# A change to a kernel

A Trainium2 kernel in raw Bass. Each change is traced through the code before it is run; then its result is given, and at the end why.

## The inputs

From the reference program:

~~~python
D_MODEL = 1024
BATCH = 1
SEQ = 256
DEPTH = 1
DEC_BATCH = 1
DEC_SEQ = 64
PAST_LEN = 128
CHUNK = 64
LEFT_CHUNKS = 8
ATT_WINDOW = LEFT_CHUNKS * CHUNK
BAND = ATT_WINDOW + CHUNK
N_HEADS = 16
HEAD_DIM = 64
D_ATT = N_HEADS * HEAD_DIM
MAX_REL = 128
N_REL = 2 * MAX_REL + 1
D_CONV = D_MODEL
CONV_WIDTH = 31
N_EXPERTS = 32
TOP_K = 4
D_EXPERT = D_MODEL
SWIGLU_LIMIT = 7.0
SWIGLU_ALPHA = 1.702
MOE_BLOCK = 128
LN_EPS = 1e-5
NEG_INF = -1e30
DN_ALPHA = (2 * DEPTH) ** 0.25
DN_BETA = (8 * DEPTH) ** -0.25
C_IN = 3 * D_ATT + 2 * D_CONV + 2 * D_MODEL
SPLITS = (D_ATT, 2 * D_ATT, 3 * D_ATT, 3 * D_ATT + D_CONV, 3 * D_ATT + 2 * D_CONV,
          3 * D_ATT + 2 * D_CONV + D_MODEL)
kernel_name = 'streaming_band_attn_conformer_conv_moe'
~~~

The reference program's inputs, by name, type and shape:

~~~text
x_prompt: float32 [1, 256, 1024]
x_sample: float32 [1, 64, 1024]
cache_k: float32 [1, 1, 128, 16, 64]
cache_v: float32 [1, 1, 128, 16, 64]
state_conv: float32 [1, 1, 30, 1024]
w_in: float32 [1, 1024, 7168]
b_in: float32 [1, 7168]
rel_bias: float32 [1, 16, 257]
w_att_o: float32 [1, 1024, 1024]
w_dw: float32 [1, 31, 1024]
b_dw: float32 [1, 1024]
conv_ln_g: float32 [1, 1024]
conv_ln_b: float32 [1, 1024]
w_pw: float32 [1, 1024, 1024]
w_out: float32 [1, 1024, 1024]
b_out: float32 [1, 1024]
ln1_g: float32 [1, 1024]
ln1_b: float32 [1, 1024]
w_router: float32 [1, 1024, 32]
b_router: float32 [1, 32]
w_gate: float32 [1, 32, 1024, 1024]
b_gate: float32 [1, 32, 1024]
w_up: float32 [1, 32, 1024, 1024]
b_up: float32 [1, 32, 1024]
w_down: float32 [1, 32, 1024, 1024]
b_down: float32 [1, 32, 1024]
ln2_g: float32 [1, 1024]
ln2_b: float32 [1, 1024]
~~~

## The kernel

This version passes the check below. Parts that the changes do not touch are left out, as marked.

~~~python
from contextlib import ExitStack
import concourse.bass as bass
from concourse import mybir
ALU = mybir.AluOpType
ACT = mybir.ActivationFunctionType
AXX = mybir.AxisListType.X
F32 = mybir.dt.float32
BF16 = mybir.dt.bfloat16
F16 = mybir.dt.float16
I32 = mybir.dt.int32
U32 = mybir.dt.uint32
P = 128
D = 1024
KC = D // P
NP_, NS_ = 256, 64
T = NP_ + NS_
TT = [(0, 128), (128, 128), (256, 64)]
# ... lines 18 to 22 left out
UEXT = 384
US = HALO + NP_ + HALO
CONVN = NP_ + HALO + NS_
# ... lines 26 to 31 stand in the diff
ROUNDS = [1, 2, 4, 1, 3, 6, 3, 1, 2]
PASS = [31, 23, 11, 17, 26, 27, 12, 13, 28, 18, 8, 19, 30, 25, 16, 29, 14, 22, 21, 10, 15, 24, 20]
NR = len(PASS)
# ... lines 35 to 45 left out
def encoder_step(nc, x_prompt, x_sample, cache_k, cache_v, state_conv, w_in, b_in, rel_bias, w_att_o,
# ... lines 47 to 54 left out
    wg_v, wu_v, wd_v = (w[0].rearrange("e (p c) n -> e p c n", p=P) for w in (w_gate, w_up, w_down))
# ... lines 56 to 62 left out
    with ctx:
        WB = KC * D
        S0 = 6 * WB
        SB = ctx.enter_context(nc.sbuf_tensor("SB", [P, S0 + 8015], F32))
        PS = ctx.enter_context(nc.psum_tensor("PS", [P, 8, 512], F32))
        def view(off, *dims, rows=P):
            n = 1
            for d in dims:
                n *= d
            ap = SB[0:rows, off:off + n]
            if len(dims) == 2:
                ap = ap.rearrange("p (a b) -> p a b", a=dims[0])
            if len(dims) == 3:
                ap = ap.rearrange("p (a b c) -> p a b c", a=dims[0], b=dims[1])
            return ap
# ... lines 78 to 88 left out
        WG, WU, WD = (wbuf[2], wbuf[0]), (wbuf[1], wbuf[5]), (wbuf[4], wbuf[3])
        ring = [view(s * 4096, KC, 512) for s in range(2)]
# ... lines 91 to 102 left out
        probs = [view(2 * WB + 4096 + i * 1152, 1152) for i in range(2)]
        ck_tok = view(2 * WB + 6400, D)
        rb_sb = view(2 * WB, NREL, rows=H)
        rev_sb = view(2 * WB + NREL, REV, rows=H)
        xtok = view(3 * WB, 3, D)
# ... lines 108 to 115 stand in the diff
        gb = view(4 * WB + 5120, KC, T)
        xT = view(5 * WB, KC, T)
        mixT = xT
        ub = view(5 * WB + 2560, KC, T)
# ... lines 120 to 137 left out
        scat = view(M0 + 1024, T)
        bias = [view16(M0 + o, BF16, Q, 256, rows=96) for o in (1344, 2362)]
        ident = view(M0 + 1856, P)
        iota = view(M0 + 1984, E)
        gates = view(M0 + 2016, 3, E)
        rank = view(M0 + 2112, 3, E)
        low = slice(96, 128)
# ... lines 145 to 152 left out
        hot = view16(M0 + 2304, BF16, 2, rows=96)
        hot16 = SB[low, M0 + 2305:M0 + 2306].bitcast(F16)
# ... lines 155 to 157 left out
        eps_c = view(M0 + 2326, 1)
        gcol = view(M0 + 2327, 3)
        onehot = view(M0 + 2330, E)
        wr = view(M0 + 512, KC, E)
        br_bc = view(M0 + 256, E)
        sm = M0 + 1024
        stats = view(sm, 3, 12)
        mv = view(sm + 36, 3, 2)
        rstd = view(sm + 42, 3)
# ... lines 167 to 170 left out
        R0 = S0 + 2560
        lg = view(R0, 3, E)
        top8 = view(R0 + 96, 3, 8)
        idx8 = view(R0 + 120, 3, 8).bitcast(U32)
        idxf = view(R0 + 144, 3 * TOPK)
        e4 = view(R0 + 168, 3, 4)
        ssum = view(R0 + 180, 3)
        rs4 = view(R0 + 184, 3)
# ... lines 179 to 184 stand in the diff
        later = view(R0 + 2400, NV, rows=1)
        nth = view(R0 + 2448, NV, rows=1)
        stay_f = view(R0 + 2496, NR, rows=1)
        one_r = view(R0 + 752, NV, rows=1)
        starts = view(R0 + 800, NV + 2, rows=1)
# ... lines 190 to 202 left out
        def sem(name):
            if name not in sems:
                sems[name] = ctx.enter_context(nc.semaphore(name))
            return sems[name]
        def apart(eng):
            eng.wait_ge(sem("tables_done"), 1)
        def load_half(eng, buf, src, name, h):
            eng.dma_start(buf[:, 4 * h:4 * h + 4, :], src[:, 4 * h:4 * h + 4, :]).then_inc(sem(f"{name}_{h}"), 16)
        def load_halves(eng, buf, src, name, used=None, count=None):
            for h in range(2):
                if used is not None:
                    eng.wait_ge(sem(used[h]), count)
                load_half(eng, buf, src, name, h)
# ... lines 216 to 227 left out
        def _(sp):
# ... lines 229 to 231 left out
            for k in range(4):
                c = slice(2 * k, 2 * k + 2)
                sp.dma_start(ring[0][:, c, :], w_in_v[:, c, 3, 0, :]).then_inc(sem(f"piece{k}" if k < 3 else "ring0"), 16)
            sp.dma_start(ring[1], w_in_v[:, :, 3, 1, :]).then_inc(sem("ring1"), 16)
            sp.dma_start(ck_tok, ck_v).then_inc(sem("ck_in"), 16)
            sp.dma_start(cv_tok, cv_v).then_inc(sem("cv_in"), 16)
            sp.dma_start(bv_bc, b_in[:, 2 * D:3 * D].broadcast_to([P, D])).then_inc(sem("bv_in"), 16)
            sp.dma_start(bout_bc, b_out.broadcast_to([P, D])).then_inc(sem("bout_in"), 16)
# ... lines 240 to 244 left out
            def group(s, src, user, count):
                sp.wait_ge(sem(user), count)
                sp.dma_start(ring[s], src).then_inc(sem(f"ring{s}"), 16)
# ... lines 248 to 280 left out
            sp.dma_start(nvp_v, vtok[:, 0:2, :]).then_inc(sem("v_out"), 16)
            sp.dma_start(nvs_v[PAST - NS_:PAST], vtok[0:NS_, 2, :]).then_inc(sem("v_out"), 16)
# ... lines 283 to 285 left out
            load_halves(sp, WG[0], wg_v[0], "wg0")
            load_half(sp, WU[0], wu_v[0], "wu0", 0)
            sp.wait_ge(sem("o_mm"), PAIRS)
# ... lines 289 to 294 stand in the diff
                sp.dma_start(ln1b_half[r], ln1_b[:, c].broadcast_to([64, 512])).then_inc(sem("ln1_in"), 16)
            sp.dma_start(wr, rows(w_router)).then_inc(sem("wr_in"), 16)
            sp.dma_start(br_bc, b_router.broadcast_to([P, E])).then_inc(sem("wr_in"), 16)
            for s in range(2):
                group(s, w_out_v[:, :, s, :], "ao_mm", 4 * (s + 1))
            sp.wait_ge(sem("k_out"), 16 * 40)
            load_half(sp, WU[0], wu_v[0], "wu0", 1)
# ... lines 302 to 313 stand in the diff
                e = sp.value_load(order[0:1, visit], min_val=0, max_val=E - 1)
                load_halves(sp, WG[par], weights(wg_v, e), f"wg{par}", ["gate_half", "gate_done"], used)
                load_halves(sp, WU[par], weights(wu_v, e), f"wu{par}", ["up_half", "up_done"], used)
                load_halves(sp, WD[par], weights(wd_v, e), f"wd{par}", ["down_half", "down_done"], used)
# ... lines 318 to 327 left out
            sp.dma_start(WG[0][:, 0, :], ln2_g.broadcast_to([P, D])).then_inc(sem("ln2_in"), 16)
            sp.dma_start(WG[0][:, 1, :], ln2_b.broadcast_to([P, D])).then_inc(sem("ln2_in"), 16)
            for half in range(2):
                r = slice(64 * half, 64 * half + 64)
                for k, row in ((5, ln2_g), (6, ln2_b)):
                    sp.dma_start(WG[0][r, k, 0:512].rearrange("p (q m) -> p q m", q=Q),
                                 split(row)[:, :, half, :].broadcast_to([64, Q, P])).then_inc(sem("ln2_in"), 16)
            for tt in range(2):
                sp.wait_ge(sem(f"y{tt}_ready"), 1)
                sp.dma_start(y_prompt[0, P * tt:P * tt + P, :], WG[0][:, 2 + tt, :]).then_inc(sem("y_out"), 16)
            sp.wait_ge(sem("y2_ready"), 1)
            for half in range(2):
                sp.dma_start(split(y_sample[0])[:, :, half, :],
                             WG[0][64 * half:64 * half + 64, 4, 0:512].rearrange("p (q m) -> p q m", q=Q)).then_inc(sem("y_out"), 16)
# ... lines 342 to 345 left out
        def _(pool):
            n = [0]
            def link(ins):
                n[0] += 1
                ins.then_inc(sem("pool_chain"), 1)
# ... lines 351 to 357 stand in the diff
                               base=0, channel_multiplier=1).then_inc(sem("ident_ready"), 1)
            pool.memset(mean_w, 1.0 / D).then_inc(sem("consts"), 1)
            pool.memset(eps_c, EPS).then_inc(sem("consts"), 1)
            pool.memset(uext[:, :, 0:HALO], 0.0).then_inc(sem("uext_zero"), 1)
            pool.iota(iota, [[1, E]], base=0, channel_multiplier=0,
# ... lines 363 to 367 left out
            for g in range(Q):
                s = slice(32 * g, 32 * g + 32)
                pool.tensor_copy(onehot[s, :], ident[s, s]).then_inc(sem("onehot_ready"), 1)
# ... lines 371 to 373 left out
            for tt, (_, r) in enumerate(TT):
                link(pool.tensor_scalar(xtok[0:r, tt, :], xtok[0:r, tt, :], ALPHA, None, ALU.mult))
                pool.tensor_tensor(xtok[0:r, tt, :], xtok[0:r, tt, :], bout_bc[0:r], ALU.add).then_inc(sem("xr_ready"), 1)
# ... lines 377 to 407 left out
            pool.wait_ge(sem("plan_set"), 4 * NR + 2 * (NR - len(STAY)))
            pool.sem_inc(sem("plan_ready"), 1)
            pool.wait_ge(sem("rank_ready"), 1)
# ... lines 411 to 416 stand in the diff
                blocks = pool.value_load(nblk[0:1, bass.ds(k, 1)], min_val=1, max_val=MAXB)
                done = pool.value_load(base[0:1, bass.ds(k, 1)], min_val=0, max_val=MAXB - 1)
# ... lines 419 to 426 stand in the diff
                                       ALU.subtract).then_inc(sem("sel_diff"), 1)
                    pool.wait_ge(sem("sel_diff"), i + 1)
                    pool.wait_ge(sem("tables_done"), 1)
                    pool.tensor_tensor(sel, sel, slotbase[:, bass.ds(done + b, 1)].rearrange("p (a s) -> p a s", a=1).broadcast_to([P, 3, SLOTS]),
                                       ALU.subtract).then_inc(sem("sel_off"), 1)
# ... lines 432 to 443 stand in the diff
            pool.tensor_tensor(sel, sel, sel, ALU.subtract).then_inc(sem("sel_ready"), 1)
            pool.wait_ge(sem("ln2_in"), 96)
            pool.wait_ge(sem("unit2"), 1)
            pool.tensor_tensor(WG[0][:, 2, :], WG[0][:, 2, :], WG[0][:, 1, :], ALU.add).then_inc(sem("y0_ready"), 1)
        @block.scalar
        def _(act):
# ... lines 450 to 457 left out
            for c in range(1, KC, 2):
                act.wait_ge(sem("xT_mm"), c + 1)
                act.copy(xT[:, c, :], PS[:, c, 0:T]).then_inc(sem("xT_odd"), 1)
            act.wait_ge(sem("par_ready"), 1)
            def tile(i, s, t, dst, func, col):
                act.wait_ge(sem("proj_mm"), i * 8 + (s * 4 + t + 1))
                c = s * 4 + t
                act.activation(dst[:, bass.ds(c, 1), :].rearrange("p a n -> p (a n)"), PS[:, t, 0:T], func,
                               bias=parT[:, bass.ds(col + c, 1)]).then_inc(sem("proj_evac"), 1)
            for i, (dst, func, col) in enumerate([(ua, ACT.Identity, 24), (ub, ACT.Sigmoid, 32),
# ... lines 468 to 471 left out
                if i == 0:
                    for c in range(KC):
                        act.wait_ge(sem("proj_mm"), c + 1)
                        act.activation(dst[:, c, :], PS[:, c, 0:T], func, bias=parT[:, col + c:col + c + 1]).then_inc(sem("proj_evac"), 1)
# ... lines 476 to 493 left out
            act.activation(rstd_c, PS[:, 5, 0:T], ACT.Sqrt, bias=eps_c).then_inc(sem("std_c"), 1)
# ... lines 495 to 506 left out
            def evac_p(j):
# ... lines 508 to 514 left out
                act.copy(pt[0:64, 896:1024], PS[0:64, 4, 384:512]).then_inc(sem("pT_ready"), 1)
            def evac_o(j):
                act.wait_ge(sem("o_mm"), j + 1)
                act.copy(oT[:, j, :], PS[:, 5, 0:T]).then_inc(sem("o_ready"), 1)
            act.activation(rsum[:, 11:12], eps_c, ACT.Exp)
            exps(0)
            for j in range(PAIRS + 1):
# ... lines 522 to 526 left out
                    evac_p(j - 1)
                evac_o(j - 1)
# ... lines 529 to 551 stand in the diff
            act.copy(rankT, PS[0:E, 5, 0:T]).then_inc(sem("rankT_ready"), 1)
            act.wait_ge(sem("tables_done"), 1)
            total = act.value_load(tbl[0:1, NV:NV + 1], min_val=1, max_val=200)
            with act.Fori(0, total) as i:
                act.wait_ge(sem("gmin"), i + 1)
                act.wait_ge(sem("h_ready"), i + 1)
                act.activation(tin, PS[:, 0, 0:256], ACT.Sigmoid, scale=SW_ALPHA).then_inc(sem("sig"), 1)
                act.wait_ge(sem("down_done"), i + 1)
                act.copy(ysb, PS[:, 2, 256:512]).then_inc(sem("y_sb"), 1)
            for tt in range(3):
                act.wait_ge(sem("var2"), tt + 1)
                act.activation(rstd[:, tt:tt + 1], mv[:, tt, 1:2], ACT.Sqrt, bias=eps_c).then_inc(sem("std2"), 1)
                if tt == 0:
                    act.wait_ge(sem("scaled2"), 1)
                    act.wait_ge(sem("rstd2"), 1)
                    act.activation(WG[0][:, 2, :], WG[0][:, 2, :], ACT.Copy, scale=rstd[:, 0:1]).then_inc(sem("unit2"), 1)
        @block.vector
        def _(dve):
            n = [0]
            def link(ins):
                n[0] += 1
                ins.then_inc(sem("dve_chain"), 1)
                dve.wait_ge(sem("dve_chain"), n[0])
# ... lines 575 to 590 left out
            for c in range(KC):
                dve.wait_ge(sem("proj_evac"), 4 + 8 + c + 1)
                dve.tensor_tensor(uext[:, c, HALO:HALO + NP_], ua[:, c, 0:NP_], ub[:, c, 0:NP_], ALU.mult).then_inc(sem("u_ready"), 1)
                dve.tensor_tensor(uext[:, c, US:US + NS_], ua[:, c, NP_:T], ub[:, c, NP_:T], ALU.mult).then_inc(sem("u_ready"), 1)
            dve.wait_ge(sem("iota_ready"), 2)
            dve.wait_ge(sem("onehot_ready"), Q)
# ... lines 597 to 602 left out
            for c in range(KC):
                dve.tensor_scalar(yc[:, c, :], uext[:, c, 0:CONVN], dwT[:, c, 0:1], parT[:, 56 + c:57 + c],
                                  ALU.mult, ALU.add).then_inc(sem("conv"), 1)
            with dve.Fori(1, KW) as k:
                for c in range(KC):
                    dve.wait_ge(sem("conv"), k * KC + (c + 1 - KC))
                    dve.scalar_tensor_tensor(
                        yc[:, c, :], uext[:, c, bass.ds(k, CONVN)],
                        dwT[:, c, bass.ds(k, 1)], yc[:, c, :], ALU.mult, ALU.add).then_inc(sem("conv"), 1)
            dve.wait_ge(sem("conv"), KW * KC)
            dve.tensor_reduce(y_sum, yc.rearrange("p c n -> p n c"), AXX, ALU.add).then_inc(sem("y_summed"), 1)
# ... lines 614 to 631 left out
            dve.tensor_reduce(sq_sum, sq.rearrange("p c n -> p n c"), AXX, ALU.add).then_inc(sem("sq_summed"), 1)
# ... lines 633 to 641 left out
            dve.tensor_tensor(zc, zc, over_chunks(rstd_c, T), ALU.mult).then_inc(sem("z_norm"), 1)
# ... lines 643 to 681 left out
            for j in range(PAIRS):
                normalise(j)
                if j + 1 < PAIRS:
                    if j >= 1:
                        dve.wait_ge(sem("p_mm"), j)
# ... lines 687 to 784 stand in the diff
            dve.scalar_tensor_tensor(key, total_row, 64.0, tie, ALU.mult, ALU.subtract)
            link(dve.tensor_tensor(diag[:, 1, :], total_row, ident[0:E, 0:E], ALU.mult))
            dve.tensor_tensor(diag[:, 2, :], iota[0:E, 0:E], ident[0:E, 0:E], ALU.mult)
            link(dve.tensor_tensor(diag[:, 0, :], key, ident[0:E, 0:E], ALU.mult))
            link(dve.tensor_reduce(cols, diag, AXX, ALU.add))
            dve.tensor_scalar(over, slotbase[0:E, 0:MAXB], cols[:, 1:2], None, ALU.is_lt)
            link(dve.tensor_scalar(key, key, cols[:, 0:1], None, ALU.is_gt))
            dve.tensor_reduce(cols[:, 1:2], over, AXX, ALU.add)
# ... lines 793 to 798 stand in the diff
            dve.tensor_copy(order, PS[0:1, 6, 0:NV])
            dve.tensor_tensor(base, PS[0:1, 6, 128:128 + NV], nth, ALU.max)
# ... lines 801 to 805 left out
            dve.tensor_copy(tbl3[:, 0:NR], three).then_inc(sem("tables_done"), 1)
            dve.wait_ge(sem("tables_done"), 1)
            def turn_x():
                dve.transpose(xg, by_chunk(PS[:, 3, 0:256])).then_inc(sem("xg_ready"), 1)
# ... lines 810 to 816 stand in the diff
                    src = x_part(2, half).rearrange("p (q h m) -> p q h m", q=2, h=2)[:, :, h, :]
                    dst = yacc[64 * h:64 * h + 64, 2 * D + 256 * half:2 * D + 256 * half + 256].rearrange("p (q m) -> p q m", q=2)
                    ins = dve.tensor_scalar(dst, src, ALPHA, None, ALU.mult)
            link(ins)
            def add_tile(i, tt):
# ... lines 822 to 828 left out
                dve.scalar_tensor_tensor(y, ps, gcol[:, tt:tt + 1], y, ALU.mult, ALU.add).then_inc(sem("yadd"), 1)
            with dve.Fori(0, NV) as k:
                first = dve.value_load(tbl[0:1, bass.ds(k, 1)], min_val=0, max_val=200)
                blocks = dve.value_load(nblk[0:1, bass.ds(k, 1)], min_val=1, max_val=MAXB)
                done = dve.value_load(base[0:1, bass.ds(k, 1)], min_val=0, max_val=MAXB - 1)
                e = dve.value_load(order[0:1, bass.ds(k, 1)], min_val=0, max_val=E - 1)
                with dve.Fori(0, blocks) as b:
# ... lines 836 to 839 left out
                    dve.tensor_tensor(tin, tin, PS[:, 0, 0:256], ALU.mult).then_inc(sem("gsig"), 1)
# ... lines 841 to 843 left out
                    dve.wait_ge(sem("gsig"), i + 2)
                    dve.wait_ge(sem("upc"), i + 1)
                    dve.scalar_tensor_tensor(PS[:, 1, 0:256], PS[:, 1, 0:256], 1.0, tin, ALU.add, ALU.mult).then_inc(sem("h_ready"), 1)
                    add_tile(i, 1)
                    dve.wait_ge(sem("h_ready"), i + 2)
                    dve.transpose(hT, by_chunk(PS[:, 1, 0:256])).then_inc(sem("hT_ready"), 1)
                    dve.wait_ge(sem("gath_mm"), i + 3)
# ... lines 851 to 853 left out
                    dve.wait_ge(sem("tables_done"), 1)
                    dve.tensor_copy(gcol.rearrange("p (t a) -> p t a", a=1), gates[:, :, bass.ds(e, 1)]).then_inc(sem("gcol_set"), 1)
                    dve.wait_ge(sem("bc_mm"), i + 2)
                    dve.wait_ge(sem("tables_done"), 1)
                    dve.tensor_scalar(scat, PS[:, 0, 0:T], slotcol[:, bass.ds(done + b, 1)], None, ALU.is_equal).then_inc(sem("scat_ready"), 1)
                    dve.wait_ge(sem("gcol_set"), i + 1)
            total = dve.value_load(tbl[0:1, NV:NV + 1], min_val=1, max_val=200)
            def var2(tt):
# ... lines 862 to 865 left out
                dve.bn_aggr(mv[:, tt, :], stats[:, tt, :]).then_inc(sem("var2"), 1)
                dve.wait_ge(sem("var2"), tt + 1)
            def scaled2(tt):
                dve.scalar_tensor_tensor(WG[0][:, 2 + tt, :], yacc[:, D * tt:D * tt + D], mv[:, tt, 0:1], WG[0][:, 0, :],
                                         ALU.subtract, ALU.mult).then_inc(sem("scaled2"), 1)
            def rstd2(tt):
                dve.wait_ge(sem("std2"), tt + 1)
                dve.reciprocal(rstd[:, tt:tt + 1], rstd[:, tt:tt + 1]).then_inc(sem("rstd2"), 1)
# ... lines 874 to 877 left out
            dve.scalar_tensor_tensor(y1, PS[:, 0:4, 0:256], gcol[:, 1:2], y1, ALU.mult, ALU.add).then_inc(sem("yadd"), 1)
# ... lines 879 to 886 left out
            dve.wait_ge(sem("rstd2"), 2)
            dve.scalar_tensor_tensor(WG[0][:, 3, :], WG[0][:, 3, :], rstd[:, 1:2], WG[0][:, 1, :], ALU.mult, ALU.add).then_inc(sem("y1_ready"), 1)
# ... lines 889 to 895 stand in the diff
            dve.wait_ge(sem("rstd2"), 3)
            dve.scalar_tensor_tensor(v, v, rstd[:, 2:3], WG[0][:, 6, 0:512], ALU.mult, ALU.add).then_inc(sem("y2_ready"), 1)
        @block.tensor
        def _(pe):
# ... lines 900 to 919 left out
            def proj(i):
                for s in range(2):
                    pe.wait_ge(sem(f"ring{s}"), i * 16 + 16)
                    channels(s, lambda t: pe.wait_ge(sem("proj_evac"), i * 8 + (4 * s + t + 1)))
            for c in range(KC):
                if c % 2 == 0:
                    pe.wait_ge(sem(f"piece{c // 2}" if c < 6 else "ring0"), 16)
# ... lines 927 to 935 left out
            pe.wait_ge(sem("ring1"), 16)
# ... lines 937 to 964 left out
            def values(s, tt):
                t0, r = TT[tt]
# ... lines 967 to 976 left out
            pe.wait_ge(sem("ring0"), 16 * 7)
# ... lines 978 to 981 left out
            pe.wait_ge(sem("ring1"), 16 * 7)
# ... lines 983 to 1000 left out
            def pointwise(j, part):
                s, t = j // 4, j % 4
                if part == 0:
                    if t == 0:
                        pe.wait_ge(sem(f"ring{s}"), 16 * 8)
# ... lines 1006 to 1064 left out
            for t in range(KC):
                s = t // 4
                if t % 4 == 0:
                    pe.wait_ge(sem(f"ring{s}"), 16 * 9)
                if t >= 4:
                    pe.wait_ge(sem("mix_ready"), t - 3)
                for c in range(KC):
                    ins = pe.matmul(PS[:, t % 4, 0:T], ring[s][:, c, P * (t % 4):P * (t % 4) + P], oT[:, c, :],
                                    start=(c == 0), stop=(c == KC - 1))
# ... lines 1074 to 1094 stand in the diff
                    out = PS[:, 2 * tt + c // 4, P * (c % 4):P * (c % 4) + P] if tt < 2 else PS[:, 4 + 3 * (c // 4), 64 * (c % 4):64 * (c % 4) + 64]
                    ins = pe.transpose(out, src, ident[o:o + r, o:o + r])
                ins.then_inc(sem("x1T_mm"), 1)
            def logits(tt):
# ... lines 1099 to 1119 stand in the diff
                    r = TT[s][1]
                    for o in range(0, P, m):
# ... lines 1122 to 1142 stand in the diff
            pe.matmul(PS[0:1, 6, 64:64 + NV], ident[0:1, 0:1], less, start=False, stop=True)
            pe.matmul(PS[0:1, 6, 128:128 + NV], cols[:, 1:2], at_visit, start=True, stop=False)
            pe.matmul(PS[0:1, 6, 128:128 + NV], ident[0:1, 0:1], later, start=False, stop=True).then_inc(sem("order_mm"), 1)
            def gather(sel):
# ... lines 1147 to 1152 left out
                ins.then_inc(sem("gath_mm"), 1)
            def gate_or_up(bank, buf, loaded, count, which, half, done, hot_count=None):
                for c in range(KC):
                    if c % 4 == 0:
                        pe.wait_ge(sem(f"{loaded}_{c // 4}"), count)
                    if c == 4 and hot_count is not None:
                        pe.wait_ge(sem("hot_ready"), hot_count)
# ... lines 1160 to 1162 left out
                    if c == KC // 2 - 1:
                        ins.then_inc(sem(half), 1)
# ... lines 1165 to 1167 left out
                ins.then_inc(sem(done), 1)
            def combine(i, tt, bank=4):
                for h in range(2 if tt == 2 else 1):
                    for q in range(Q):
                        r = slice(32 * q, 32 * q + 32)
                        if tt < 2:
                            ins = pe.matmul(PS[:, bank + q, 0:256], scat[r, P * tt:P * tt + P], ysb[r, :], start=True, stop=True)
                        else:
                            ins = pe.matmul(PS[64 * h:64 * h + 64, bank + q, 0:P], scat[r, NP_:T], ysb[r, P * h:P * h + P],
                                            start=True, stop=True)
# ... lines 1178 to 1183 stand in the diff
            pe.wait_ge(sem("rankT_ready"), 1)
            with pe.Fori(0, NR) as q:
                held = pe.value_load(stay_in[0:1, bass.ds(q, 1)], min_val=16, max_val=16 * len(STAY))
                three = pe.value_load(tbl3[0:1, bass.ds(q, 1)], min_val=0, max_val=200 * 65793)
                starts = [three & 255, (three >> 8) & 255, three >> 16]
                for par in range(2):
                    loaded = held if par == 0 else q * 16 + 16
                    with pe.Fori(starts[par], starts[par + 1]) as i:
                        pe.wait_ge(sem("xg_ready"), i + 1)
                        pe.wait_ge(sem("gsig"), i + 1)
                        pe.wait_ge(sem("scat_ready"), i + 1)
# ... lines 1195 to 1200 stand in the diff
                        pe.wait_ge(sem("yadd"), i * 3 + 4)
                        combine(i, 1)
                        pe.wait_ge(sem("sel_ready"), i + 3)
                        gather(sel)
                        pe.wait_ge(sem("gsig"), i + 2)
                        pe.matmul(PS[:, 0, 0:T], hot16[:, 0:1].broadcast_to([E, P]), rankT, start=True, stop=True).then_inc(sem("bc_mm"), 1)
                        pe.wait_ge(sem("yadd"), i * 3 + 5)
                        combine(i, 2)
                        pe.wait_ge(sem("hT_ready"), i + 2)
                        for ck in range(KC):
                            if ck % 4 == 0:
                                pe.wait_ge(sem(f"wd{par}_{ck // 4}"), loaded)
# ... lines 1213 to 1219 left out
            pe.wait_ge(sem("y_sb"), total + 1)
            pe.wait_ge(sem("scat_ready"), total + 1)
            pe.wait_ge(sem("yadd"), total * 3 + 3)
            combine(total, 0)
            pe.wait_ge(sem("h_ready"), total + 1)
            pe.wait_ge(sem("hT_ready"), total + 1)
# ... lines 1226 to 1250 left out
~~~

## The check

Each version is built for the chip and then run in the instruction-level simulator with its race detector on. The run must end, and the outputs must be finite and agree with the reference within bounds. A version can fail by a data race, a semaphore race, a deadlock, NaN or inf, wrong values, a read of memory that it has not written, or a refusal by the build. The simulator fills memory that was never written with NaN and refuses most reads of bytes that still belong to an earlier tile.

## Change 1, to the kernel above

~~~diff
--- before.py
+++ after.py
@@ -26,6 +26,9 @@
 E = 32
 TOPK = 4
 SLOTS = 32
+LOGIT_BANK = [5, 6, 0]
+NORM_PLACE = [2, 3, 1]
+TURN_PLACE = [1, 3, 2]
 Q = P // SLOTS
 MAXB = T // SLOTS
 STAY = [0, 9, 2, 7, 4, 1, 3, 5, 6]
@@ -108,8 +111,10 @@
         vtok = view(3 * WB + 3072, 3, D)
         cv_tok = view(3 * WB + 6144, D)
         ckT = view(3 * WB + 7168, KC, P)
-        x1T = view(3 * WB + 3072, KC, T)
-        ln1g_half, ln1b_half = (view(3 * WB + 6144 + i * 512, 512) for i in range(2))
+        mixo = view(3 * WB + 3072, KC, T)
+        x1T = view(3 * WB + 5632, KC, T)
+        ln1g_half = view(3 * WB + 2 * D + 512, 512)
+        ln1b_half = view(S0 + 2 * D, 512)
         ua = view(4 * WB, KC, T)
         zc = ua
         ga = view(4 * WB + 2560, KC, T)
@@ -179,6 +184,7 @@
         ntop = view(R0 + 188, 3)
         term = view(R0 + 192, 3, TOPK, E)
         chosen = view16(R0 + 576, BF16, 3, E)
+        pick = view(R0 + 640, 2, E)
         sel0 = view(R0 + 2208, 3, SLOTS)
         above_at = view(R0 + 2304, NV, rows=E)
         less = view(R0 + 2352, NV, rows=1)
@@ -289,6 +295,7 @@
             sp.wait_ge(sem("bias_ready"), 1)
             sp.dma_start(ln1g_bc, ln1_g.broadcast_to([P, D])).then_inc(sem("ln1_in"), 16)
             sp.dma_start(ln1b_bc, ln1_b.broadcast_to([P, D])).then_inc(sem("ln1_in"), 16)
+            sp.wait_ge(sem("xr2_ready"), 1)
             for half in range(2):
                 r, c = slice(64 * half, 64 * half + 64), slice(512 * half, 512 * half + 512)
                 sp.dma_start(ln1g_half[r], ln1_g[:, c].broadcast_to([64, 512])).then_inc(sem("ln1_in"), 16)
@@ -302,12 +309,16 @@
             load_half(sp, WU[1], wu_v[1], "wu1", 1)
             sp.wait_ge(sem("mix_ready"), KC)
             load_halves(sp, WD[0], wd_v[0], "wd0")
+            load_half(sp, WU[1], wu_v[1], "wu1", 0)
+            sp.wait_ge(sem("out_mm"), 1)
+            load_half(sp, WG[1], wg_v[1], "wg1", 0)
             sp.wait_ge(sem("out_mm"), 3)
-            load_halves(sp, WG[1], wg_v[1], "wg1")
-            load_half(sp, WU[1], wu_v[1], "wu1", 0)
+            load_half(sp, WG[1], wg_v[1], "wg1", 1)
             sp.wait_ge(sem("v_out"), 32)
-            sp.wait_ge(sem("logit_mm"), 2)
-            load_halves(sp, WD[1], wd_v[1], "wd1")
+            sp.wait_ge(sem("x1_ready"), 3)
+            load_half(sp, WD[1], wd_v[1], "wd1", 0)
+            sp.wait_ge(sem("logit_mm"), 3)
+            load_half(sp, WD[1], wd_v[1], "wd1", 1)
             sp.wait_ge(sem("tables_done"), 1)
             def expert(par, after, visit):
                 used = sp.value_load(tbl[0:1, after], min_val=1, max_val=200)
@@ -351,7 +362,7 @@
                 pool.wait_ge(sem("pool_chain"), n[0])
             pool.sem_inc(sem("proj_evac"), 4)
             pool.sem_inc(sem("yadd"), 3)
-            for name in ("gsig", "h_ready", "y_sb", "hT_ready", "bc_mm", "gath_mm", "sel_ready"):
+            for name in ("gsig", "scat_ready", "h_ready", "y_sb", "hT_ready", "bc_mm", "gath_mm", "sel_ready"):
                 pool.sem_inc(sem(name), 1)
             link(pool.memset(ident, 0.0))
             pool.affine_select(ident, ident, pattern=[[-1, P]], compare_op=ALU.not_equal, fill=1.0,
@@ -411,6 +422,7 @@
             link(pool.tensor_tensor(sel0, rank[:, :, 0:1].broadcast_to([P, 3, SLOTS]),
                                     iota.rearrange("p (a s) -> p a s", a=1).broadcast_to([P, 3, SLOTS]), ALU.subtract))
             pool.tensor_scalar(sel0, sel0, 0.0, None, ALU.is_equal).then_inc(sem("sel0_ready"), 1)
+            pool.wait_ge(sem("sel0_ready"), 1)
             pool.wait_ge(sem("tables_done"), 1)
             with pool.Fori(0, NV) as k:
                 first = pool.value_load(tbl[0:1, bass.ds(k, 1)], min_val=0, max_val=200)
@@ -419,8 +431,13 @@
                 e = pool.value_load(order[0:1, bass.ds(k, 1)], min_val=0, max_val=E - 1)
                 with pool.Fori(0, blocks) as b:
                     i = first + b
+                    pool.wait_ge(sem("bc_mm"), i + 1)
+                    pool.wait_ge(sem("sel_ready"), i + 1)
+                    pool.wait_ge(sem("tables_done"), 1)
+                    pool.tensor_copy(hot[:, 0:1], onehot[0:96, bass.ds(e, 1)]).then_inc(sem("hot_ready"), 1)
+                    pool.tensor_copy(hot16[:, 0:1], onehot[low, bass.ds(e, 1)]).then_inc(sem("hot_ready"), 1)
+                    pool.wait_ge(sem("hot_ready"), i * 2 + 2)
                     pool.wait_ge(sem("gath_mm"), i + 1)
-                    pool.wait_ge(sem("sel_ready"), i + 1)
                     pool.wait_ge(sem("tables_done"), 1)
                     pool.tensor_tensor(sel, rank[:, :, bass.ds(e, 1)].broadcast_to([P, 3, SLOTS]),
                                        iota.rearrange("p (a s) -> p a s", a=1).broadcast_to([P, 3, SLOTS]),
@@ -432,12 +449,6 @@
                     pool.wait_ge(sem("tables_done"), 1)
                     pool.wait_ge(sem("sel_off"), i + 1)
                     pool.tensor_scalar(sel, sel, 0.0, None, ALU.is_equal).then_inc(sem("sel_ready"), 1)
-                    pool.wait_ge(sem("bc_mm"), i + 1)
-                    pool.wait_ge(sem("sel_ready"), i + 2)
-                    pool.wait_ge(sem("tables_done"), 1)
-                    pool.tensor_copy(hot[:, 0:1], onehot[0:96, bass.ds(e, 1)]).then_inc(sem("hot_ready"), 1)
-                    pool.tensor_copy(hot16[:, 0:1], onehot[low, bass.ds(e, 1)]).then_inc(sem("hot_ready"), 1)
-                    pool.wait_ge(sem("hot_ready"), i * 2 + 2)
             total = pool.value_load(tbl[0:1, NV:NV + 1], min_val=1, max_val=200)
             pool.wait_ge(sem("gath_mm"), total + 1)
             pool.wait_ge(sem("sel_ready"), total + 1)
@@ -529,23 +540,26 @@
                 if j + 1 < PAIRS:
                     exps(j + 1)
             def std1(tt):
-                r = P
-                act.wait_ge(sem("var1"), tt + 1)
-                act.activation(rstd[0:r, tt:tt + 1], mv[0:r, tt, 1:2], ACT.Sqrt, bias=eps_c[0:r]).then_inc(sem("std1"), 1)
+                act.wait_ge(sem("var1"), NORM_PLACE[tt])
+                act.activation(rstd[:, tt:tt + 1], mv[:, tt, 1:2], ACT.Sqrt, bias=eps_c).then_inc(sem("std1"), 1)
             def turned_x1(tt):
-                act.wait_ge(sem("x1T_mm"), tt + 1)
+                act.wait_ge(sem("x1T_mm"), TURN_PLACE[tt])
                 act.copy(x1T[:, :, P * tt:P * tt + P], PS[:, 2 * tt:2 * tt + 2, :].rearrange("p b (c n) -> p (b c) n", c=4))\
                    .then_inc(sem("x1T_a"), 1)
             act.wait_ge(sem("xr_ready"), 3)
             act.copy(xtok[64:128, 2, 0:512], xtok[0:64, 2, 512:D]).then_inc(sem("xr2_ready"), 1)
             act.wait_ge(sem("v_out"), 32)
+            std1(2)
             std1(0)
+            turned_x1(0)
             std1(1)
-            turned_x1(0)
+            act.wait_ge(sem("x1T_mm"), TURN_PLACE[2])
+            for half in range(2):
+                ins = act.copy(x1T[:, 4 * half:4 * half + 4, NP_:T], PS[:, 4 + 3 * half, 0:256].rearrange("p (c n) -> p c n", c=4))
+            ins.then_inc(sem("x1T_a"), 1)
             turned_x1(1)
-            std1(2)
-            for tt in range(3):
-                act.wait_ge(sem("top_ready"), 1 + tt // 2)
+            for tt in (0, 2, 1):
+                act.wait_ge(sem("top_ready"), TURN_PLACE[tt])
                 act.activation(e4[:, tt, :], top8[:, tt, 0:4], ACT.Exp, bias=ntop[:, tt:tt + 1],
                                accum_out=ssum[:, tt:tt + 1]).then_inc(sem("e4_ready"), 1)
             act.wait_ge(sem("rankT_mm"), 1)
@@ -687,98 +701,80 @@
                     score(j + 1)
                 dve.wait_ge(sem("pw_mm"), j + 1)
                 dve.tensor_tensor(mixT[:, j, :], PS[:, 6 + j % 2, 0:T], gb[:, j, :], ALU.mult).then_inc(sem("pw_evac"), 1)
+            dve.wait_ge(sem("v_out"), 32)
             for t in range(KC):
                 dve.wait_ge(sem("ao_mm"), t + 1)
                 ins = dve.tensor_tensor(ga[:, t, :], PS[:, t % 4, 0:T], ga[:, t, :], ALU.mult)
                 link(ins)
-                dve.tensor_tensor(mixT[:, t, :], mixT[:, t, :], ga[:, t, :], ALU.add).then_inc(sem("mix_ready"), 1)
+                dve.tensor_tensor(mixo[:, t, :], mixT[:, t, :], ga[:, t, :], ALU.add).then_inc(sem("mix_ready"), 1)
             dve.wait_ge(sem("xr_ready"), 3)
             dve.wait_ge(sem("xr2_ready"), 1)
             def unit(tt, n):
-                dve.wait_ge(sem("std1"), tt + 1)
+                dve.wait_ge(sem("std1"), NORM_PLACE[tt])
                 link(dve.reciprocal(rstd[:, tt:tt + 1], rstd[:, tt:tt + 1]))
             def norm1(tt):
                 v = xtok[:, tt, :]
                 w = v.rearrange("p (s n) -> p s n", s=2)
-                dve.wait_ge(sem("out_mm"), tt + 1)
+                dve.wait_ge(sem("out_mm"), NORM_PLACE[tt])
                 dve.tensor_tensor(w, w, PS[:, 2 * tt:2 * tt + 2, :], ALU.add).then_inc(sem("x1_pre"), 1)
-                dve.wait_ge(sem("x1_pre"), tt + 1)
+                dve.wait_ge(sem("x1_pre"), NORM_PLACE[tt])
                 for s in range(2):
                     ins = dve.bn_stats(stats[:, tt, 6 * s:6 * s + 6], v[:, 512 * s:512 * s + 512])
                 link(ins)
                 dve.bn_aggr(mv[:, tt, :], stats[:, tt, :]).then_inc(sem("var1"), 1)
-                dve.wait_ge(sem("var1"), tt + 1)
-                dve.wait_ge(sem("ln1_in"), 96)
+                dve.wait_ge(sem("var1"), NORM_PLACE[tt])
                 dve.scalar_tensor_tensor(v, v, mv[:, tt, 0:1], ln1g_bc, ALU.subtract, ALU.mult)
                 unit(tt, P)
                 dve.scalar_tensor_tensor(xs[:, D * tt:D * tt + D], v, rstd[:, tt:tt + 1], ln1b_bc, ALU.mult, ALU.add)\
                    .then_inc(sem("x1_ready"), 1)
-            def halves_aggregated(done):
+            def halves_aggregated(done, count):
                 link(dve.tensor_copy(stats[0:64, 2, 6:12], stats[64:128, 2, 0:6]))
                 link(dve.bn_aggr(mv[0:64, 2, :], stats[0:64, 2, :]))
                 dve.tensor_copy(mv[64:128, 2, :], mv[0:64, 2, :]).then_inc(sem(done), 1)
-                dve.wait_ge(sem(done), 3)
+                dve.wait_ge(sem(done), count)
             def norm1_small():
                 v = xtok[:, 2, 0:512]
-                dve.wait_ge(sem("out_mm"), 3)
+                dve.wait_ge(sem("out_mm"), NORM_PLACE[2])
                 dve.tensor_tensor(v, v, PS[:, 4, :], ALU.add).then_inc(sem("x1_pre"), 1)
-                dve.wait_ge(sem("x1_pre"), 3)
+                dve.wait_ge(sem("x1_pre"), NORM_PLACE[2])
                 link(dve.bn_stats(stats[:, 2, 0:6], v))
-                halves_aggregated("var1")
+                halves_aggregated("var1", NORM_PLACE[2])
+                dve.wait_ge(sem("ln1_in"), 96)
                 dve.scalar_tensor_tensor(v, v, mv[:, 2, 0:1], ln1g_half, ALU.subtract, ALU.mult)
                 unit(2, P)
                 dve.scalar_tensor_tensor(xs[:, 2 * D:2560], v, rstd[:, 2:3], ln1b_half, ALU.mult, ALU.add).then_inc(sem("x1_ready"), 1)
+            def picked(tt):
+                dve.wait_ge(sem("logit_mm"), TURN_PLACE[tt])
+                link(dve.tensor_tensor(lg[:, tt, :], PS[:, LOGIT_BANK[tt], 0:E], br_bc, ALU.add))
+                link(dve.max(top8[:, tt, :], lg[:, tt, :]))
+                dve.tensor_scalar(ntop[:, tt:tt + 1], top8[:, tt, 0:1], -1.0, None, ALU.mult).then_inc(sem("top_ready"), 1)
+                link(dve.max_index(idx8[:, tt, :], top8[:, tt, :], lg[:, tt, :]))
+                at = slice(TOPK * tt, TOPK * tt + TOPK)
+                link(dve.tensor_copy(idxf[:, at], idx8[:, tt, 0:TOPK]))
+                link(dve.tensor_tensor(term[:, tt, :, :], iota.rearrange("p (a e) -> p a e", a=1).broadcast_to([P, TOPK, E]),
+                                       idxf[:, at].rearrange("p (k a) -> p k a", a=1).broadcast_to([P, TOPK, E]), ALU.is_equal))
+                link(dve.tensor_tensor(pick, term[:, tt, 0:2, :], term[:, tt, 2:4, :], ALU.add))
+                dve.tensor_tensor(chosen[:, tt, :], pick[:, 0, :], pick[:, 1, :], ALU.add).then_inc(sem("chosen_ready"), 1)
+                dve.wait_ge(sem("chosen_ready"), TURN_PLACE[tt])
+            norm1_small()
             for tt in range(2):
                 norm1(tt)
-            norm1_small()
             dve.wait_ge(sem("x1_ready"), 3)
             dve.wait_ge(sem("wr_in"), 32)
-            def largest(tiles, bank):
-                n = tiles.stop - tiles.start
-                link(dve.tensor_tensor(lg[:, tiles, :], PS[:, bank, 0:n * E].rearrange("p (t e) -> p t e", t=n),
-                                       br_bc.rearrange("p (a e) -> p a e", a=1).broadcast_to([P, n, E]), ALU.add))
-                for tt in range(tiles.start, tiles.stop):
-                    ins = dve.max(top8[:, tt, :], lg[:, tt, :])
-                link(ins)
-                dve.tensor_scalar(ntop[:, tiles], top8[:, tiles, 0], -1.0, None, ALU.mult).then_inc(sem("top_ready"), 1)
-            def shares(tiles):
-                n = tiles.stop - tiles.start
-                for tt in range(tiles.start, tiles.stop):
-                    ins = dve.max_index(idx8[:, tt, :], top8[:, tt, :], lg[:, tt, :])
-                link(ins)
-                at = slice(TOPK * tiles.start, TOPK * tiles.stop)
-                link(dve.tensor_copy(idxf[:, at].rearrange("p (t k) -> p t k", t=n), idx8[:, tiles, 0:TOPK]))
-                def by_expert(v):
-                    return v.rearrange("p (k a) -> p k a", a=1).broadcast_to([P, n * TOPK, E])
-                terms = term[:, tiles, :, :].rearrange("p t k e -> p (t k) e")
-                link(dve.tensor_tensor(terms, iota.rearrange("p (a e) -> p a e", a=1).broadcast_to([P, n * TOPK, E]),
-                                       by_expert(idxf[:, at]), ALU.is_equal))
-                dve.wait_ge(sem("e4_ready"), tiles.stop)
-                link(dve.reciprocal(rs4[:, tiles], ssum[:, tiles]))
-                link(dve.tensor_tensor(e4[:, tiles, :], e4[:, tiles, :],
-                                       rs4[:, tiles].rearrange("p (t a) -> p t a", a=1).broadcast_to([P, n, TOPK]), ALU.mult))
-                link(dve.tensor_tensor(terms, terms, by_expert(e4[:, tiles, :].rearrange("p t k -> p (t k)")), ALU.mult))
-                link(dve.tensor_tensor(term[:, tiles, 0:2, :], term[:, tiles, 0:2, :], term[:, tiles, 2:4, :], ALU.add))
-                link(dve.tensor_tensor(gates[:, tiles, :], term[:, tiles, 0, :], term[:, tiles, 1, :], ALU.add))
-                dve.tensor_scalar(chosen[:, tiles, :], gates[:, tiles, :], 0.0, None, ALU.is_gt).then_inc(sem("chosen_ready"), 1)
-            dve.wait_ge(sem("v_out"), 32)
-            dve.wait_ge(sem("x1T_mm"), 3)
-            for half in range(2):
-                ins = dve.tensor_copy(x1T[:, 4 * half:4 * half + 4, NP_:T], PS[:, 4 + 3 * half, 0:256].rearrange("p (c n) -> p c n", c=4))
-            ins.then_inc(sem("x1T_d"), 1)
-            dve.wait_ge(sem("logit_mm"), 1)
-            largest(slice(0, 2), 5)
-            shares(slice(0, 2))
+            picked(0)
             link(dve.tensor_copy(tie, iota[0:E, 0:E]))
             link(dve.memset(tie[:, 0:1], -1e6))
             link(dve.memset(tie[:, 1:2], 1e6))
             link(dve.memset(one_r, 1.0))
             link(dve.memset(starts, 0.0))
-            dve.wait_ge(sem("logit_mm"), 2)
-            largest(slice(2, 3), 6)
-            shares(slice(2, 3))
+            picked(2)
+            picked(1)
+            dve.wait_ge(sem("e4_ready"), 3)
+            link(dve.reciprocal(rs4, ssum))
+            link(dve.tensor_tensor(e4, e4, rs4.rearrange("p (t a) -> p t a", a=1).broadcast_to([P, 3, TOPK]), ALU.mult))
+            terms = term.rearrange("p t k e -> p (t k) e")
+            link(dve.tensor_tensor(terms, terms, e4.rearrange("p t (k a) -> p (t k) a", a=1).broadcast_to([P, 3 * TOPK, E]), ALU.mult))
             dve.wait_ge(sem("rank_mm"), 1)
-            dve.wait_ge(sem("chosen_ready"), 2)
             link(dve.tensor_tensor(rank, PS[:, 7, 0:3 * E].rearrange("p (t e) -> p t e", t=3), chosen, ALU.mult))
             dve.tensor_scalar(rank, rank, -1.0, None, ALU.add).then_inc(sem("rank_ready"), 1)
             total_row = PS[0:E, 7, 3 * E:4 * E]
@@ -793,6 +789,8 @@
             link(dve.tensor_reduce(above, key, AXX, ALU.add))
             dve.wait_ge(sem("plan_ready"), 1)
             dve.tensor_scalar(at_visit, above_at, above, None, ALU.is_equal).then_inc(sem("at_visit_ready"), 1)
+            link(dve.tensor_tensor(term[:, :, 0:2, :], term[:, :, 0:2, :], term[:, :, 2:4, :], ALU.add))
+            dve.tensor_tensor(gates, term[:, :, 0, :], term[:, :, 1, :], ALU.add).then_inc(sem("gates_ready"), 1)
             dve.wait_ge(sem("order_mm"), 1)
             link(dve.tensor_scalar(groups, PS[0:1, 6, 64:64 + NV], 1.0, None, ALU.max))
             link(dve.tensor_tensor_scan(starts[:, 1:NV + 1], one_r, groups, 0.0, ALU.mult, ALU.add))
@@ -810,7 +808,7 @@
             dve.wait_ge(sem("gath_mm"), 2)
             turn_x()
             dve.wait_ge(sem("gT_mm"), 1)
-            dve.tensor_copy(scat, PS[:, 4, 0:T]).then_inc(sem("scat_ready"), 1)
+            dve.tensor_copy(scat, PS[:, 4, 0:T]).then_inc(sem("first_scat"), 1)
             dve.tensor_scalar(yacc[:, 0:2 * D], xs[:, 0:2 * D], ALPHA, None, ALU.mult)
             for half in range(2):
                 for h in range(2):
@@ -889,7 +887,7 @@
             y2 = yacc[:, 2 * D:2 * D + 512]
             dve.wait_ge(sem("yadd"), total * 3 + 6)
             link(dve.bn_stats(stats[:, 2, 0:6], y2))
-            halves_aggregated("var2")
+            halves_aggregated("var2", 3)
             v = WG[0][:, 4, 0:512]
             link(dve.scalar_tensor_tensor(v, y2, mv[:, 2, 0:1], WG[0][:, 5, 0:512], ALU.subtract, ALU.mult))
             rstd2(2)
@@ -1074,21 +1072,24 @@
                 ins.then_inc(sem("ao_mm"), 1)
             pe.wait_ge(sem("pw_evac"), PAIRS)
             pe.wait_ge(sem("mix_ready"), KC)
-            for s in range(2):
-                pe.wait_ge(sem(f"ring{s}"), 16 * 10)
-                for tt in range(2):
-                    for c in range(KC):
-                        ins = pe.matmul(PS[:, 2 * tt + s, :], mixT[:, c, P * tt:P * tt + P], ring[s][:, c, :],
-                                        start=(c == 0), stop=(c == KC - 1))
-                    if s == 1:
-                        ins.then_inc(sem("out_mm"), 1)
+            def out_tile(s, tt):
+                for c in range(KC):
+                    ins = pe.matmul(PS[:, 2 * tt + s, :], mixo[:, c, P * tt:P * tt + P], ring[s][:, c, :],
+                                    start=(c == 0), stop=(c == KC - 1))
+                return ins
+            pe.wait_ge(sem("ring0"), 16 * 10)
+            out_tile(0, 0)
+            out_tile(0, 1)
+            pe.wait_ge(sem("ring1"), 16 * 10)
             for c in range(KC):
                 for s in range(2):
-                    ins = pe.matmul(PS[64 * s:64 * s + 64, 4, :], mixT[:, c, NP_:T], ring[s][:, c, :], start=(c == 0), stop=(c == KC - 1))
+                    ins = pe.matmul(PS[64 * s:64 * s + 64, 4, :], mixo[:, c, NP_:T], ring[s][:, c, :], start=(c == 0), stop=(c == KC - 1))
             ins.then_inc(sem("out_mm"), 1)
+            out_tile(1, 0).then_inc(sem("out_mm"), 1)
+            out_tile(1, 1).then_inc(sem("out_mm"), 1)
             def turn_x1(tt):
                 r = TT[tt][1]
-                pe.wait_ge(sem("x1_ready"), tt + 1)
+                pe.wait_ge(sem("x1_ready"), NORM_PLACE[tt])
                 for c in range(KC):
                     src = x_part(tt, c // 4)[:, P * (c % 4):P * (c % 4) + P]
                     o = 64 * (c // 4) if tt == 2 else 0
@@ -1099,21 +1100,28 @@
                 t0, r = TT[tt]
                 for c in range(KC):
                     for o in range(0, P, r):
-                        ins = pe.matmul(PS[o:o + r, 5 + tt // 2, E * (tt % 2):E * (tt % 2) + E], x1T[:, c, t0:t0 + r], wr[:, c, :],
+                        ins = pe.matmul(PS[o:o + r, LOGIT_BANK[tt], 0:E], x1T[:, c, t0:t0 + r], wr[:, c, :],
                                         start=(c == 0), stop=(c == KC - 1))
                 return ins
+            def keep_clock(times, bank=1):
+                for _ in range(times):
+                    pe.matmul(PS[:, bank, 0:KC * E], ident, wr.rearrange("p c e -> p (c e)"), start=True, stop=True)
             turn_x1(0)
+            turn_x1(2)
+            pe.wait_ge(sem("wr_in"), 32)
+            keep_clock(1, 6)
+            pe.wait_ge(sem("x1T_a"), TURN_PLACE[0])
+            logits(0).then_inc(sem("logit_mm"), 1)
+            keep_clock(2)
+            pe.wait_ge(sem("x1T_a"), TURN_PLACE[2])
+            logits(2).then_inc(sem("logit_mm"), 1)
+            keep_clock(2)
             turn_x1(1)
-            pe.wait_ge(sem("wr_in"), 32)
-            pe.wait_ge(sem("x1T_a"), 1)
-            logits(0)
-            turn_x1(2)
-            pe.wait_ge(sem("x1T_a"), 2)
+            keep_clock(2)
+            pe.wait_ge(sem("x1T_a"), TURN_PLACE[1])
             logits(1).then_inc(sem("logit_mm"), 1)
-            pe.wait_ge(sem("x1T_d"), 1)
-            logits(2).then_inc(sem("logit_mm"), 1)
+            keep_clock(4)
             pe.wait_ge(sem("tri_ready"), 2)
-            pe.wait_ge(sem("chosen_ready"), 1)
             def ranked(out, tt):
                 m = TT[tt][1]
                 for s in range(tt + 1):
@@ -1122,21 +1130,18 @@
                         w = ones16[0:r, 0:m] if s < tt else tri[0:r, 0:m]
                         ins = pe.matmul(out[o:o + m], w, chosen[0:r, s, :], start=(s == 0), stop=(s == tt))
                 return ins
-            for tt in range(2):
+            pe.wait_ge(sem("chosen_ready"), 3)
+            for tt in range(3):
                 ranked(PS[:, 7, E * tt:E * tt + E], tt)
-            pe.wait_ge(sem("chosen_ready"), 2)
-            ranked(PS[:, 7, 2 * E:3 * E], 2)
             for s, (_, r) in enumerate(TT):
                 ins = pe.matmul(PS[:, 7, 3 * E:4 * E], ones16[0:r], chosen[0:r, s, :], start=(s == 0), stop=(s == 2))
             ins.then_inc(sem("rank_mm"), 1)
+            keep_clock(1)
             pe.wait_ge(sem("rank_ready"), 1)
             for tt, (t0, r) in enumerate(TT):
                 ins = tr(PS[0:E, 5, t0:t0 + r], rank[0:r, tt, :])
             ins.then_inc(sem("rankT_mm"), 1)
-            for tt, (t0, r) in enumerate(TT):
-                for q in range(Q):
-                    ins = pe.matmul(PS[32 * q:32 * q + 32, 4, t0:t0 + r], gates[0:r, tt, :], ident[0:r, 0:r], start=True, stop=True)
-            ins.then_inc(sem("gT_mm"), 1)
+            keep_clock(2)
             pe.wait_ge(sem("at_visit_ready"), 1)
             pe.matmul(PS[0:1, 6, 0:NV], cols[:, 2:3], at_visit, start=True, stop=True)
             pe.matmul(PS[0:1, 6, 64:64 + NV], cols[:, 1:2], at_visit, start=True, stop=False)
@@ -1178,6 +1183,11 @@
                 ins.then_inc(sem("comb_mm"), 1)
             pe.wait_ge(sem("sel0_ready"), 1)
             gather(sel0)
+            pe.wait_ge(sem("gates_ready"), 1)
+            for tt, (t0, r) in enumerate(TT):
+                for q in range(Q):
+                    ins = pe.matmul(PS[32 * q:32 * q + 32, 4, t0:t0 + r], gates[0:r, tt, :], ident[0:r, 0:r], start=True, stop=True)
+            ins.then_inc(sem("gT_mm"), 1)
             pe.wait_ge(sem("tables_done"), 1)
             pe.wait_ge(sem("bias_ready"), 1)
             pe.wait_ge(sem("bdown_in"), 64)
@@ -1195,6 +1205,7 @@
                         gate_or_up(0, WG[par], f"wg{par}", loaded, 0, "gate_half", "gate_done", i * 2 + 2)
                         pe.wait_ge(sem("y_sb"), i + 1)
                         pe.wait_ge(sem("yadd"), i * 3 + 3)
+                        pe.wait_ge(sem("first_scat"), 1)
                         combine(i, 0)
                         pe.wait_ge(sem("hT_ready"), i + 1)
                         gate_or_up(1, WU[par], f"wu{par}", loaded, 1, "up_half", "up_done")
~~~

### Trace

Step 1. The hunks, in order.
- Constants: `LOGIT_BANK`, `NORM_PLACE`, `TURN_PLACE`.
- Views: new `mixo` at 3WB+3072, `x1T` moves to 3WB+5632, `ln1g_half` to 3WB+2560, `ln1b_half` to S0+2048; `pick` at R0+640.
- SP: waits `xr2_ready` before the half loads; `wu1`, `wg1`, `wd1` halves are re-gated on `out_mm`, `x1_ready`, `logit_mm`.
- Pool start: `scat_ready` joins the pre-increments.
- Pool: a wait on `sel0_ready`; inside the visit loop the `hot` copies and their waits move ahead of the `sel` work.
- ACT: tile order 2, 0, 1 in norm; ACT now evacuates the small transposed tile (`x1T_d` goes); `top_ready` by `TURN_PLACE`.
- DVE: `mixo` written after `v_out`; small norm first; `picked(tt)` replaces `largest`/`shares`; gates come later with `gates_ready`; `first_scat`; `halves_aggregated` takes a count.
- PE: `out_tile`, `keep_clock` into bank 1 or 6, logits in banks 5, 6, 0, gate transposes after `gather(sel0)`, a wait on `first_scat`.

Step 2. SBUF placement in block 3. WB = 8192. `mixo` covers 3072 to 5632 and `x1T` 5632 to 8192, so they are disjoint. `mixo` lies on `vtok`; DVE first does `dve.wait_ge(sem("v_out"), 32)` and `ao_mm`. `ln1g_half` covers 2560 to 3072, the upper half of `xtok` tile 2, which the ACT copy reads before `xr2_ready`; SP waits for that. `ln1b_half` lies on the tail of `xs`, and the last small-norm instruction reads and writes it elementwise at equal addresses. What else occupied S0+2048 during the `ao` matmuls is in omitted lines, so that point stays open.

Step 3. Weight prefetch. `WU[1]` half 0 covers `mixT`; it follows `mix_ready` = 8, and PE now reads `mixo`. `WG[1]` half 0 is `ring[0]`; `out_mm` = 1 comes from the small tile, the last reader of `ring[0]`. Half 1 is `ring[1]`, free at `out_mm` = 3. `WD[1]` half 0 spans 0 to 4096 and follows `x1_ready` = 3; half 1 holds `x1T` and follows `logit_mm` = 3. Each reader is covered.

Step 4. Norm counts. DVE order 2, 0, 1 gives `out_mm`, `var1`, `std1`, `x1_ready` the places 1, 2, 3, matching `NORM_PLACE = [2, 3, 1]`. ACT runs `std1(2)`, `std1(0)`, `turned_x1(0)`, `std1(1)`. `turned_x1(0)` needs only `x1_ready` = 2 on PE, so no cycle forms with `norm1(1)`. `ln1_in` reaches 96 from six DMAs and is awaited in the first norm.

Step 5. PSUM banks. `turn_x1(0)` fills banks 0 and 1, tile 2 fills 4 and 7, tile 1 fills 2 and 3. `keep_clock(1, 6)` comes before bank 6's logits and after `pw_evac`. The first bank 1 use follows `x1T_a` = 1, so ACT's read of banks 0 and 1 has ended. Logits 1 enter bank 0 after that same read. DVE reads 5, 6, 0 at `logit_mm` 1, 2, 3. Rank sums enter bank 7 after `x1T_a` = 3. The PSUM page's bank-collision rule is kept on these lines. `keep_clock` reads `wr` after `wr_in` = 32; whether `rankT` shares those bytes is not printed.

Step 6. `picked`. `pick` takes R0+640 to 704, above `chosen` (ends at 624) and below `one_r` (752). `chosen_ready` counts 1, 2, 3 in the order 0, 2, 1. The `term` scaling waits for `e4_ready` = 3, and each 0/1 sum has already been read for `chosen`. The operands are SBUF, or one PSUM input, which VectorE accepts.

Step 7. Gates and the first scatter. DVE issues `gates_ready` before waiting for `order_mm`; PE sends `order_mm`, then runs `gather(sel0)`, then waits `gates_ready`. DVE waits `gath_mm` = 2, then `gT_mm`. No loop arises. In trip 0 PE's `scat_ready` >= 1 is met by the new pre-increment, and `first_scat` guards both `scat` and bank 4 before `combine(0, 0)`. DVE's own first `scat_ready` needs `bc_mm` = 2, which follows PE's wait, so the increments are ordered.

Step 8. The Pool visit loop: does moving `hot` forward leave every wait reachable? Start values: `bc_mm` = 1, `gath_mm` = 1, `sel_ready` = 1. PE's `gather(sel0)` brings `gath_mm` to 2.

Pool trip i = 0: `bc_mm` >= 1 and `sel_ready` >= 1 hold; `hot` is written and `hot_ready` = 2; `gath_mm` >= 1 holds; `sel` is made and `sel_ready` = 2.

Pool trip i = 1: the first line is now `pool.wait_ge(sem("bc_mm"), i + 1)`, that is `bc_mm` >= 2. The only printed increment after the start is on PE's broadcast matmul, `hot16[:, 0:1].broadcast_to([E, P]), rankT`.

Step 9. PE trip i = 0, in its unchanged order: the gate matmuls wait `hot_ready` >= 2 (met), then `combine(i, 0)`, the up projection and `combine(i, 1)`. Next come `pe.wait_ge(sem("sel_ready"), i + 3)`, `gather(sel)`, and only after them the broadcast matmul that increments `bc_mm`. PE needs `sel_ready` >= 3. The value is 2, and the third increment is the `is_equal` of Pool trip 1, which lies behind that trip's wait for `bc_mm` >= 2.

So Pool waits for PE's broadcast, while PE waits in front of that broadcast for Pool's next selection. In the old order Pool trip 1 built `sel` first, needing only `gath_mm` >= 2, and then waited for `bc_mm`. The lookahead of one block closes the cycle once the order is turned.

Step 10. Could an unseen increment break it? The counts tally without one: after `total` trips Pool waits `sel_ready` >= total + 1 (one start plus `total`), adds one more, and PE's last trip waits total + 2. DVE's `bc_mm` >= i + 2 matches one start plus one per trip. An additional `sel_ready` would let PE gather item 0's selection again in the old code. The Pool block around the loop is printed in full, and no hunk touches PE's gather and broadcast order.

Step 11. Is a second trip certain? `blocks` has `min_val=1` and there are NV visits, with `NR` = 23 passes and several visits behind them. A middle trip, i = 5, would show the same form: Pool wants `bc_mm` 6 from PE trip 4, which wants `sel_ready` 7 from Pool trip 5. The last trip is never reached, nor the zeroing of `sel`.

Step 12. Weighing. The open aliases in steps 2 and 5 rest on unseen lines and are only possible faults. The cycle between Pool trip 1 and PE trip 0 holds on every schedule and comes from printed lines. The forecast is that the run stops in the expert loop, with Pool on `bc_mm` and PE on `sel_ready`.

Verdict before the run: it deadlocks (chance of passing: 3 in 100).

### Result

The version deadlocked.

~~~text
DeadlockException: Deadlock detected!
simulate(): machine quiescent with 42 timeline(s) still parked — deadlock:
  core 0 I-1308: parked on SemWait { wait: SyncWait { sync_type: semaphore, id: 170, ant_name: Some("bc_mm"), wait_mode: sem_ge_reg, wait_value: None, wait_reg: Some("Pool_tmp_1304") }, receive_overhead_ns: 8 }
  core 0 I-2006: parked on SemWait { wait: SyncWait { sync_type: semaphore, id: 157, ant_name: Some("down_done"), wait_mode: sem_ge_reg, wait_value: None, wait_reg: Some("Activation_tmp_2000") }, receive_overhead_ns: 8 }
  core 0 I-267: parked on SemWait { wait: SyncWait { sync_type: semaphore, id: 156, ant_name: Some("down_half"), wait_mode: sem_ge_reg, wait_value: None, wait_reg: Some("SP_tmp_load_SB_232") }, receive_overhead_ns: 0 }
  core 0 I-2693: parked on SemWait { wait: SyncWait { sync_type: semaphore, id: 171, ant_name: Some("gath_mm"), wait_mode: sem_ge_reg, wait_value: None, wait_reg: Some("DVE_tmp_2690") }, receive_overhead_ns: 7 }
  core 0 I-3922: parked on SemWait { wait: SyncWait { sync_type: semaphore, id: 172, ant_name: Some("sel_ready"), wait_mode: sem_ge_reg, wait_value: None, wait_reg: Some("PE_tmp_3919") }, receive_overhead_ns: 29 }
[cut]
~~~

## Trying a fix

Steps 8 and 9 found it: Pool's I-1308 is parked on `bc_mm`, PE's I-3922 on `sel_ready`; the other printed waits likely follow, and the list is cut. PE's broadcast must precede its wait for the next selection, which keeps `hot` moved forward in Pool.

~~~diff
--- before.py
+++ after.py
@@ -1212,8 +1212,8 @@
                         pe.wait_ge(sem("yadd"), i * 3 + 4)
                         combine(i, 1)
+                        pe.wait_ge(sem("gsig"), i + 2)
+                        pe.matmul(PS[:, 0, 0:T], hot16[:, 0:1].broadcast_to([E, P]), rankT, start=True, stop=True).then_inc(sem("bc_mm"), 1)
                         pe.wait_ge(sem("sel_ready"), i + 3)
                         gather(sel)
-                        pe.wait_ge(sem("gsig"), i + 2)
-                        pe.matmul(PS[:, 0, 0:T], hot16[:, 0:1].broadcast_to([E, P]), rankT, start=True, stop=True).then_inc(sem("bc_mm"), 1)
                         pe.wait_ge(sem("yadd"), i * 3 + 5)
                         combine(i, 2)
~~~

PE trip 0 now raises `bc_mm` to 2 after needing only `combine(0, 1)` and `gsig` 2. Pool trip 1 can write `hot`, build `sel` and raise `sel_ready` to 3, which releases `gather(sel)`. Bank 0 keeps its `gsig` guard, and `bc_mm` still follows both readers of `hot`. The remaining risk is a fault further on that the deadlock hid, such as the new first-scatter counts or an alias in left-out lines. Chance of passing: 85 in 100.

The patched version passed the check.

The run confirms that the cycle is gone in the simulator; the patched version was not run on a chip. The patch cures the fault and keeps `hot` early. "PE's broadcast must precede" is too strong: moving Pool's `hot` copies behind the selection would also serve. "needing only" omits the earlier waits of trip 0. "both readers of `hot`" rests on left-out lines.

## Why change 1 failed

The deciding rule comes from the code: PE consumes the selection one block ahead. Whatever Pool awaits before it builds that selection has to be issued by PE before PE waits for it. Before the change, Pool built the selection first and only then waited for `bc_mm`, so PE's order of gather and broadcast was harmless. The wait cycle would hang a chip too; the Trainium skill's page Debugging Trainium Hangs lists unsatisfiable semaphore waits as a cause. Not run on one.

The trace in hindsight. The forecast was right. Steps 8 and 9 decided it; the counts in steps 10 and 11 hold on recounting.

Step 1 is inexact on `wu1`: its half 0 moves from behind `out_mm` = 3 to behind `mix_ready`, as step 3 has it, and not onto any of the three semaphores named.

Step 5 is false in "Logits 1 enter bank 0" and "DVE reads 5, 6, 0 at `logit_mm` 1, 2, 3". `LOGIT_BANK = [5, 6, 0]` is indexed by tile: tile 2 uses bank 0 at `logit_mm` 2, after `x1T_a` = 2, and tile 1 uses bank 6 at 3. The DVE order is 5, 0, 6.

Steps 2 and 5 left the aliases at `ln1b_half` and `rankT` open on left-out lines. The patched version keeps both placements and passes, so the checker finds no fault there; the chip is not settled. Step 10 argued from counts against increments in left-out lines, and the deadlock bears it out. The run of the patched version showed no second fault.

To carry over. When a semaphore wait is moved earlier in a loop body, ahead of an increment that the consumer awaits, run trips 0 and 1 against the consumer's order: if the consumer wants the next trip's product (`i + 3` here) before it issues the awaited increment, the moved wait closes a cycle.
